# A change to a kernel

A Trainium2 kernel in Tile for eight cores. Each change is traced through the code before it is run; then its result is given, and at the end why.

## The inputs

From the reference program:

~~~python
D_MODEL = 1024
BATCH = 1
SEQ = 256
DEPTH = 2
GRID_W = 64
HEAD_DIM = 64
RMS_EPS = 1e-6
NEG_INF = -1e30
Q_BLOCK = 128
A_HEADS = 4
NA_ROWS_MAX = 8
NA_COLS = 16
B_HEADS = 4
DILATED_BRANCHES = ((128, 1), (512, 4), (2048, 16))
C_HEADS = 8
C_KV_HEADS = 2
ROPE_THETA = 10000.0
A_W = A_HEADS * HEAD_DIM
B_W = B_HEADS * HEAD_DIM
C_W = C_HEADS * HEAD_DIM
C_KV_W = C_KV_HEADS * HEAD_DIM
MIX_W = A_W + B_W + C_W
IN_SPLITS = (A_W, A_W, A_W, B_W, B_W, B_W, C_W, C_KV_W, C_KV_W)
IN_COLS = sum(IN_SPLITS)
N_GROUPS = 4
EXPERTS_PER_GROUP = 8
N_EXPERTS = N_GROUPS * EXPERTS_PER_GROUP
TOP_K_IN_GROUP = 2
D_EXPERT = 512
MOE_BLOCK = 256
kernel_name = "hybrid_na_dilated_gqa_hiermoe_encoder"
_drawn_inputs = setup_float32
def setup_float32(seed: int = 0) -> dict:
    key = jax.random.key(0)
    ks = jax.random.split(key, 16)
    f32 = jnp.float32
    nrm = jax.random.normal
    return {
        "x": nrm(ks[0], (BATCH, SEQ, D_MODEL), f32),
        "norm1_g": 1.0 + 0.05 * nrm(ks[1], (DEPTH, D_MODEL), f32),
        "w_in": nrm(ks[2], (DEPTH, D_MODEL, IN_COLS), f32) * D_MODEL ** -0.5,
        "qk_norm_g": 1.0 + 0.05 * nrm(ks[3], (DEPTH, 3, 2, HEAD_DIM), f32),
        "na_rpb": 0.1 * nrm(ks[4], (DEPTH, A_HEADS, 2 * NA_ROWS_MAX - 1, 2 * NA_COLS - 1), f32),
        "mix_norm_g": 1.0 + 0.05 * nrm(ks[5], (DEPTH, MIX_W), f32),
        "w_out": nrm(ks[6], (DEPTH, MIX_W, D_MODEL), f32) * MIX_W ** -0.5,
        "norm2_g": 1.0 + 0.05 * nrm(ks[7], (DEPTH, D_MODEL), f32),
        "w_router_group": nrm(ks[8], (DEPTH, D_MODEL, N_GROUPS), f32) * D_MODEL ** -0.5,
        "b_router_group": 0.01 * nrm(ks[9], (DEPTH, N_GROUPS), f32),
        "w_router_expert": nrm(ks[10], (DEPTH, D_MODEL, N_EXPERTS), f32) * D_MODEL ** -0.5,
        "b_router_expert": 0.01 * nrm(ks[11], (DEPTH, N_EXPERTS), f32),
        "w_gate": nrm(ks[12], (DEPTH, N_EXPERTS, D_MODEL, D_EXPERT), f32) * D_MODEL ** -0.5,
        "w_up": nrm(ks[13], (DEPTH, N_EXPERTS, D_MODEL, D_EXPERT), f32) * D_MODEL ** -0.5,
        "w_down": nrm(ks[14], (DEPTH, N_EXPERTS, D_EXPERT, D_MODEL), f32) * D_EXPERT ** -0.5,
    }
def setup_float32(seed=0):
    import zlib
    import numpy as np
    out = dict(_drawn_inputs(seed))
    spreads = {}
    factors = {'b_router_group': 5.938, 'b_router_expert': 3.823}
    for name, (base, spread) in spreads.items():
        noise = np.random.default_rng([zlib.crc32(name.encode()), seed]).standard_normal(out[name].shape)
        drawn = base * np.exp(spread * noise) if base else spread * noise
        out[name] = jnp.asarray(drawn.astype(out[name].dtype))
    for name, factor in factors.items():
        out[name] = (out[name] * factor).astype(out[name].dtype)
    return out
def setup_inputs():
    return {k: jnp.asarray(v).astype(jnp.bfloat16) for k, v in setup_float32(0).items()}
~~~

## The kernel

This version passes the check below. Parts that the changes do not touch are left out, as marked.

~~~python
import contextlib
import ml_dtypes
import numpy as np
import concourse.bass as bass
import concourse.tile as tile
from concourse import mybir
BF = mybir.dt.bfloat16
F32 = mybir.dt.float32
I32 = mybir.dt.int32
U32 = mybir.dt.uint32
ALU = mybir.AluOpType
ACT = mybir.ActivationFunctionType
X = mybir.AxisListType.X
ALLC = ("core_a", "core_b", "hbm")
GROUPS = [list(range(8))]
EPS = 1e-6
CAP = 64
def input_shard_spec():
    return {
        "x": (None, None, ALLC),
        "norm1_g": (None, ALLC),
        "norm2_g": (None, ALLC),
        "w_out": (None, None, ALLC),
        "w_router_group": (None, ALLC, None),
        "w_router_expert": (None, ALLC, None),
        "w_gate": (None, ALLC, None, None),
        "w_up": (None, ALLC, None, None),
        "w_down": (None, ALLC, None, None),
    }
def _pack(cols, dt):
    off, out, o = {}, [], 0
    for k, v in cols.items():
        off[k] = (o, v.shape[1])
        o += v.shape[1]
        out.append(np.broadcast_to(v, (128, v.shape[1])))
    return np.concatenate(out, 1).astype(dt), off
def _const_f32():
    p = np.arange(128)
    cols = {}
# ... lines 40 to 44 left out
    for j in range(2):
        t = 128 * j + p
        for ax, pos in enumerate((t // 64, t % 64)):
# ... lines 48 to 50 left out
            sin[:, j, ax, 1] = np.sin(ang)
    cols["cos"] = cos.reshape(128, 128)
    cols["sin"] = sin.reshape(128, 128)
    return _pack(cols, np.float32)
def _const_bf():
    p = np.arange(128)
    cols = {}
    cols["ident"] = np.eye(128)
    cols["tri"] = (p[:, None] < p[None, :]).astype(np.float32)
    cols["ones"] = np.ones((128, 128))
    cols["iota"] = np.arange(256.0)[None]
    return _pack(cols, ml_dtypes.bfloat16)
def _core_tables():
    p = np.arange(128)
    keys = np.arange(256)
    tabs = np.zeros((8, 128, 2, 512), np.float32)
    for core in range(8):
        for j in range(2):
            q = 128 * j + p
            if core < 4:
                c = q % 64
                st = np.clip(c - 8, 0, 48)
                kc = keys % 64
                ok = (kc[None] >= st[:, None]) & (kc[None] < st[:, None] + 16)
                b = np.where(ok, 0.0, -1e30)
            else:
                h = core - 4
                slope = 2.0 ** (-8.0 * (h + 1) / 4)
                d = np.abs(q[:, None] - keys[None])
                cnt = (d <= 64).astype(int) + ((d % 4 == 0) & (d <= 256)) + ((d % 16 == 0) & (d <= 1024))
                b = np.where(cnt > 0, -slope * d + np.log(np.maximum(cnt, 1)), -1e30)
            hi = b.astype(ml_dtypes.bfloat16).astype(np.float64)
            lo = np.where(b < -1e29, 0.0, b - hi)
            tabs[core, :, 0, j * 256:(j + 1) * 256] = hi
            tabs[core, :, 1, j * 256:(j + 1) * 256] = lo
    flip = np.zeros((8, 128, 128), np.float32)
    for core in range(4):
        for hh in range(2):
            for u in range(64):
                flip[core, 64 * hh + 63 - u, 64 * hh + u] = 1.0
    full = np.concatenate([tabs.reshape(8, 128, 1024), flip], 2).astype(ml_dtypes.bfloat16)
    iot = np.zeros((8, 128, 8), np.uint32)
    for core in range(8):
        iot[core, :, 0:4] = np.arange(4) + 4 * core
        iot[core, :, 4:8] = np.arange(4)
    return full, iot
def kernel(tc, ins, outs):
# ... lines 98 to 107 left out
    with contextlib.ExitStack() as ctx:
        const = ctx.enter_context(tc.sbuf_pool(name="const", bufs=1))
        wexp = ctx.enter_context(tc.sbuf_pool(name="wexp", bufs=5))
        wattn = ctx.enter_context(tc.sbuf_pool(name="wattn", bufs=2))
        ex = ctx.enter_context(tc.sbuf_pool(name="ex", bufs=1))
        sb = ctx.enter_context(tc.sbuf_pool(name="sb", bufs=1))
        sm = ctx.enter_context(tc.sbuf_pool(name="sm", bufs=1))
        psm = ctx.enter_context(tc.psum_pool(name="psm", bufs=4))
        psg = ctx.enter_context(tc.psum_pool(name="psg", bufs=2))
        pst = ctx.enter_context(tc.psum_pool(name="pst", bufs=2))
        def mmt(shape, dt=F32, name="mmt"):
            return psm.tile(shape, dt, tag="mm", name=name)
        def tt(shape, dt=F32, name="tt"):
            return pst.tile(shape, dt, tag="t", name=name)
        cf = const.tile([128, cf_np.shape[1]], F32, name="cf")
        cb = const.tile([128, cb_np.shape[1]], BF, name="cb")
        def CF(k):
            o, n = cf_off[k]
            return cf[:, o:o + n]
        def CB(k):
            o, n = cb_off[k]
            return cb[:, o:o + n]
        ident = CB("ident")
        xin = const.tile([128, 2, 128], BF, name="xin")
        nc.sync.dma_start(out=xin[:], in_=ins["x"][0].rearrange("(j p) c -> p j c", p=128))
        gnb = const.tile([128, 4], BF, name="gnb")
# ... lines 134 to 136 left out
        depth = 4
        def small(out, in_):
            small_q.append((out, in_))
        def flush(n=99):
            for o, i_ in small_q[:n]:
                nc.sync.dma_start(out=o, in_=i_)
            del small_q[:n]
        def bulk(out, in_):
            i = nc.sync.dma_start(out=out, in_=in_)
            if len(bulk_q) >= depth:
                tc.add_manual_dep(i.ins, bulk_q[-depth].ins.name,
                                  mybir.DependencyInfo(mybir.DependencyClass.Sync, mybir.DependencyReason.DATA), reason="pace")
            bulk_q.append(i)
            flush(1)
        win_t, wout_t, gqk_t, rp_t, wr_t, rb_t, g2_t = [], [], [], [], [], [], []
        def load_win(l):
            win = wattn.tile([128, 8, 384], BF, name="win", bufs=1)
            w = ins["w_in"][l].rearrange("(k p) n -> p k n", p=128)
            ab = (pid // 4) * 768 + (pid % 4) * 64
            starts = [ab, pid * 64 + 1536, ab + 256, (pid // 4) * 64 + 2048, ab + 512, (pid // 4) * 64 + 2176]
            for i, s in enumerate(starts):
                bulk(win[:, :, 64 * i:64 * i + 64], w[:, :, bass.ds(s, 64)])
            win_t.append(win)
        def load_small(l):
            gq = wattn.tile([128, 4, 64], BF, name="gq")
# ... lines 162 to 165 left out
            rp = wattn.tile([128, 2, 256], BF, name="rp")
# ... lines 167 to 172 left out
        def load_small2(l):
            wrb = wattn.tile([128, 36], BF, name="wrb")
# ... lines 175 to 177 left out
            rbb = wattn.tile([128, 40], BF, name="rbb")
# ... lines 179 to 182 left out
            g2 = wattn.tile([128, 128], BF, name="g2")
            small(g2[:], ins["norm2_g"][l:l + 1, :].broadcast_to([128, 128]))
            g2_t.append(g2)
        def load_wout(l):
            wo = wattn.tile([128, 8, 128], BF, name="wo")
            for s in range(2):
                bulk(wo[64 * s:64 * s + 64, :, :], ins["w_out"][l, 512 * s:512 * s + 512, :].rearrange("(r d) n -> d r n", d=64))
            wout_t.append(wo)
        wts = [[], []]
        def load_expert(l, e):
            wg = wexp.tile([128, 8, 512], BF, name="wg")
            wu = wexp.tile([128, 8, 512], BF, name="wu")
            wd = wexp.tile([128, 4, 1024], BF, name="wd")
            for src, dst in ((ins["w_gate"], wg), (ins["w_up"], wu), (ins["w_down"], wd)):
                kk = dst.shape[1]
                v = src[l, e].rearrange("(k p) n -> p k n", p=128)
                for hh in range(4):
                    ks = slice(hh * kk // 4, (hh + 1) * kk // 4)
                    bulk(dst[:, ks, :], v[:, ks, :])
            wts[l].append((wg, wu, wd))
        tab = const.tile([128, 1152], BF, name="tab")
        flip = tab[:, 1024:1152]
        iot = const.tile([128, 8], U32, name="iot")
        mg = const.tile([128, 2], BF, name="mg")
# ... lines 207 to 225 left out
        onec = const.tile([128, 1], F32, name="onec")
        nc.vector.memset(onec[:], 1.0 / 1024)
        blk = const.tile([128, 2], F32, name="blk")
# ... lines 229 to 231 left out
        nhalf = const.tile([128, 8], F32, name="nhalf")
        nc.vector.memset(nhalf[:], -0.5)
        gn = const.tile([128, 4], F32, name="gn")
        mgf = const.tile([128, 2], F32, name="mgf")
        hTall = ex.tile([128, 8, 256], BF, name="hTall")
        OTall = ex.tile([128, 8, 256], BF, name="OTall")
        h2all = ex.tile([128, 8, 256], BF, name="h2all")
        yrc = ex.tile([128, 8, 256], BF, name="yrc")
        lga = [ex.tile([128, 8, 82], F32, name="lga")] * 2
        s1a = [ex.tile([128, 8, 2], F32, name=f"s1a{l}") for l in range(2)]
        s2a = [ex.tile([128, 8, 4], F32, name=f"s2a{l}") for l in range(2)]
        oall = [hTall[:, 4 * j:4 * j + 4, :].rearrange("p a (b c) -> p (a b) c", b=2) for j in range(2)]
        shared = [hTall, OTall, h2all, yrc, lga[0], *s1a, *s2a]
        AG = "R p f -> S p R f"
        x2 = sb.tile([128, 2, 128], F32, name="x2")
        nc.gpsimd.tensor_copy(x2[:], xin[:])
        with tc.collective(replica_groups=GROUPS, shared_outs=[t[:] for t in shared], sems=16) as cc:
            sems = cc.sems
            def send(dst, src, sem):
                cc.remote_dma_broadcast_einops(dst, src, remote_sem=sem, repeat=AG)
            def recv(dst, sem):
                cc.wait_inc(sem, 16, acquire=[dst])
            def rsqrt(v, shape, name, bufs=1):
                r = sm.tile(shape, F32, name=name, bufs=bufs)
                n = int(np.prod(shape[1:]))
                nh = nhalf[:, 0:n]
                if len(shape) == 3:
                    nh = nh.rearrange("p (a b) -> p a b", a=shape[1])
                nc.gpsimd.tensor_tensor(r[:], v[:], nh, ALU.pow)
                return r
            x1T = None
            for l in range(2):
                S = sems[7 * l:7 * l + 7]
                xgT = sb.tile([128, 256], BF, name="xgT")
                xT = sb.tile([128, 256], F32, name="xT")
# ... lines 267 to 284 left out
                sq1 = sb.tile([128, 256], F32, name="sq1")
# ... lines 286 to 289 left out
                ss1 = sm.tile([128, 2], F32, name="ss1")
                nc.vector.tensor_copy(ss1[:], pss[:])
                send(s1a[l][:], ss1[:], S[1])
                if l == 1:
# ... lines 294 to 296 left out
                    x2 = sb.tile([128, 2, 128], F32, name="x2")
                    nc.scalar.copy(x2[:], ptx[:])
                gq = gqk_t[l]
                gcos = sb.tile([128, 2, 2, 64], F32, name="gcos")
                gsin = sb.tile([128, 2, 2, 64], F32, name="gsin")
                gs = sb.tile([128, 4, 64], F32, name="gs")
# ... lines 303 to 315 left out
                v1 = sm.tile([128, 2], F32, name="v1")
                nc.vector.tensor_reduce(v1[:], s1a[l][:].rearrange("p r j -> p j r"), X, ALU.add)
                nc.vector.tensor_scalar(v1[:], v1[:], EPS, None, ALU.add)
                ev1 = sm.tile([128, 2], F32, name="ev1")
                nc.vector.tensor_scalar(ev1[:], v1[:], EPS, None, ALU.mult)
                r1 = rsqrt(v1, [128, 2], "r1")
                qkT = sb.tile([128, 2, 2, 128], BF, name="qkT")
                V = sb.tile([128, 2, 128], BF, name="V")
                for j in range(2):
# ... lines 325 to 328 left out
                    sq = sm.tile([128, 4, 64], F32, name="sqp", tag="s1k", bufs=4)
                    nc.scalar.activation(sq[:].rearrange("p a b -> p (a b)"), pp[:, 0:256], ACT.Square)
                    ss4 = sm.tile([128, 4], F32, name="ss4", bufs=2)
                    nc.vector.tensor_reduce(ss4[:], sq[:], X, ALU.add)
                    r4v = sm.tile([128, 4], F32, name="r4v", bufs=2)
# ... lines 334 to 336 left out
                    un = sm.tile([128, 2, 2, 64], F32, name="un", tag="s1k", bufs=4)
                    nc.vector.tensor_tensor(un[:, :, 0, :], ppv[:, :, 0, :], gs[:, 0:4:2, :], ALU.mult)
                    ca = sm.tile([128, 2, 64], F32, name="ca", bufs=2)
                    nc.vector.tensor_tensor(ca[:], ppv[:, :, 1, :], gcos[:, j], ALU.mult)
                    cs = sm.tile([128, 2, 64], F32, name="cs", bufs=2)
# ... lines 342 to 347 left out
                    qk = sm.tile([128, 4, 64], BF, name="qk", bufs=2)
                    nc.vector.tensor_tensor(qk[:], un[:].rearrange("p q s d -> p (q s) d"),
                                            r4[:].unsqueeze(2).broadcast_to([128, 4, 64]), ALU.mult)
                    nc.scalar.activation(V[:, j, :], pp[:, 256:384], ACT.Copy, scale=r1[:, j:j + 1])
                    pq = tt([128, 2, 128], BF, name="pq")
                    for i in range(2):
                        nc.tensor.transpose(pq[:, i, :], qk[:].rearrange("p a b -> p (a b)")[:, 128 * i:128 * i + 128], ident)
                    nc.vector.tensor_copy(qkT[:, :, j, :], pq[:])
                if l == 0:
                    nc.gpsimd.tensor_copy(mgf[:], mg[:])
                sca = [psg.tile([128, 256], F32, name=f"scA{j}", tag="gu") for j in range(2)]
                scc = mmt([128, 512], name="scC")
                sc = [sca[0][:], sca[1][:], scc[:, 0:256], scc[:, 256:512]]
                for j in range(2):
                    nc.tensor.matmul(sc[j], lhsT=ident, rhs=tab[:, 256 * j:256 * j + 256], start=True, stop=False)
                    nc.tensor.matmul(sc[j], lhsT=flip, rhs=rp_t[l][:, j, :], start=False, stop=False)
                    nc.tensor.matmul(sc[j], lhsT=ident, rhs=tab[:, 512 + 256 * j:768 + 256 * j], start=False, stop=False)
                for s in range(2):
                    for j in range(2):
                        nc.tensor.matmul(sc[2 * s + j], lhsT=qkT[64 * s:64 * s + 64, 0, j, :],
                                         rhs=qkT[64 * s:64 * s + 64, 1].rearrange("p a b -> p (a b)"), start=(s == 1), stop=True)
                nm = sm.tile([128, 4], F32, name="nm")
                lsum = sm.tile([128, 4], F32, name="lsum")
                rl = sm.tile([128, 4], F32, name="rl")
                P = sb.tile([128, 4, 256], BF, name="P")
                PT = sb.tile([128, 2, 2, 2, 128], BF, name="PT")
                op = mmt([128, 256], name="op")
                for s in range(2):
                    for j in range(2):
                        i = 2 * s + j
                        nc.vector.tensor_reduce(nm[:, i:i + 1], sc[i], X, ALU.max, negate=True)
                        nc.scalar.activation(P[:, i, :], sc[i], ACT.Exp, bias=nm[:, i:i + 1],
                                             accum_out=lsum[:, i:i + 1])
                for s in range(2):
                    ptp = tt([128, 2, 2, 128], BF, name="ptp")
                    for j in range(2):
                        i = 2 * s + j
# ... lines 385 to 396 left out
                OT = sb.tile([128, 256], BF, name="OT")
                nc.vector.tensor_scalar(OT[:], op[:], mgf[:, l:l + 1], None, ALU.mult)
                sqo = sb.tile([128, 256], F32, name="sq1")
# ... lines 400 to 404 left out
                sso = sm.tile([128, 4], F32, name="sso")
# ... lines 406 to 409 left out
                gv_ = sm.tile([128, 2, 3], F32, name="gv")
# ... lines 411 to 425 left out
                x1 = sb.tile([128, 2, 128], F32, name="x1")
                ta = sm.tile([128, 2, 128], F32, name="ta", tag="s1k", bufs=4)
                tb = sm.tile([128, 2, 128], F32, name="tb", tag="s1k", bufs=4)
                h2u = sb.tile([128, 2, 128], BF, name="h2u")
                lgp = sm.tile([128, 2, 41], F32, name="lgp")
                junk = sm.tile([128, 128], F32, name="junk")
# ... lines 432 to 435 left out
                tcc = sm.tile([128, 2, 128], F32, name="tcc", tag="s1k", bufs=4)
# ... lines 437 to 445 left out
                x1T = sb.tile([128, 256], F32, name="x1T")
# ... lines 447 to 449 left out
                wrg = sm.tile([128, 40], F32, name="wrg")
# ... lines 451 to 460 left out
                if l == 0:
                    x1gT = sb.tile([128, 256], F32, name="x1gT")
# ... lines 463 to 466 left out
                v2 = sm.tile([128, 2], F32, name="v2")
                nc.vector.tensor_reduce(v2[:], lgv[:, :, 40, :], X, ALU.add)
                nc.vector.tensor_scalar(v2[:], v2[:], 1.0 / 1024, EPS, ALU.mult, ALU.add)
                r2 = rsqrt(v2, [128, 2], "r2")
                lgs = sm.tile([128, 2, 40], F32, name="lgs")
                nc.vector.tensor_reduce(lgs[:], lgv[:, :, 0:40, :], X, ALU.add)
                h2n = sb.tile([128, 2, 8, 128], BF, name="h2n")
                for j in range(2):
                    nc.scalar.activation(h2n[:, j], h2all[:, :, 128 * j:128 * j + 128], ACT.Copy, scale=r2[:, j:j + 1])
                lg = sm.tile([128, 2, 40], F32, name="lg")
                for j in range(2):
                    nc.vector.scalar_tensor_tensor(lg[:, j], lgs[:, j, 0:40], r2[:, j:j + 1], rb_t[l][:], ALU.mult, ALU.add)
                g8v = sm.tile([128, 2, 8], F32, name="g8v")
                g8i = sm.tile([128, 2, 8], U32, name="g8i")
                for j in range(2):
                    nc.vector.max(g8v[:, j], lg[:, j, 0:8])
                for j in range(2):
                    nc.vector.max_index(g8i[:, j], g8v[:, j], lg[:, j, 0:8])
                pen = sm.tile([128, 2, 4], F32, name="pen")
                nc.vector.tensor_tensor(pen[:], iot[:, 4:8].unsqueeze(1).broadcast_to([128, 2, 4]),
                                        g8i[:, :, 0:1].broadcast_to([128, 2, 4]), ALU.not_equal)
                em = sm.tile([128, 2, 4, 8], F32, name="em")
# ... lines 489 to 491 left out
                e8v = sm.tile([128, 2, 8], F32, name="e8v")
                e8i = sm.tile([128, 2, 8], U32, name="e8i")
# ... lines 494 to 497 left out
                eq = sm.tile([128, 2, 2, 4], F32, name="eq")
                nc.vector.tensor_tensor(eq[:], iot[:, 0:4].unsqueeze(1).unsqueeze(1).broadcast_to([128, 2, 2, 4]),
                                        e8i[:, :, 0:2].unsqueeze(3).broadcast_to([128, 2, 2, 4]), ALU.is_equal)
                M = sm.tile([128, 2, 4], BF, name="M")
                nc.vector.tensor_tensor(M[:], eq[:, :, 0], eq[:, :, 1], ALU.add)
                Mn = sm.tile([128, 2, 4], BF, name="Mn")
                nc.vector.tensor_scalar(Mn[:], M[:], 1.0, 1024.0, ALU.subtract, ALU.mult)
                pr = tt([128, 3, 4], name="pr")
                nc.tensor.matmul(pr[:, 0], lhsT=CB("tri"), rhs=M[:, 0], start=True, stop=False)
                nc.tensor.matmul(pr[:, 0], lhsT=ident, rhs=Mn[:, 0], start=False, stop=True)
                nc.tensor.matmul(pr[:, 1], lhsT=CB("tri"), rhs=M[:, 1], start=True, stop=False)
                nc.tensor.matmul(pr[:, 1], lhsT=CB("ones"), rhs=M[:, 0], start=False, stop=False)
                nc.tensor.matmul(pr[:, 1], lhsT=ident, rhs=Mn[:, 1], start=False, stop=True)
                for j in range(2):
                    nc.tensor.matmul(pr[:, 2], lhsT=CB("ones"), rhs=M[:, j], start=(j == 0), stop=(j == 1))
                rk = sb.tile([128, 3, 4], F32, name="rk")
                nc.vector.tensor_copy(rk[:], pr[:])
                cnt = sb.tile([128, 5], I32, name="cnt")
                def onehot(dst, es, b):
                    n = len(range(4)[es])
                    nc.vector.tensor_tensor(dst, CB("iota")[:, 64 * b:64 * b + 64].unsqueeze(1).unsqueeze(1).broadcast_to([128, 2, n, 64]),
                                            rk[:, 0:2, es].unsqueeze(3).broadcast_to([128, 2, n, 64]), ALU.is_equal)
                O1 = sb.tile([128, 2, 4, 64], BF, name="O1")
                for hf in range(2):
                    es = slice(2 * hf, 2 * hf + 2)
                    onehot(O1[:, :, es, :], es, 0)
                ngm = sm.tile([128, 2], F32, name="ngm")
                nc.gpsimd.tensor_scalar(ngm[:], g8v[:, :, 0], -1.0, None, ALU.mult)
                gex = sm.tile([128, 2, 4], F32, name="gex")
                gsum = sm.tile([128, 2], F32, name="gsum")
                for j in range(2):
                    nc.scalar.activation(gex[:, j], lg[:, j, 0:4], ACT.Exp, bias=ngm[:, j:j + 1], accum_out=gsum[:, j:j + 1])
                dl = sm.tile([128, 2], F32, name="dl")
                nc.gpsimd.tensor_tensor(dl[:], e8v[:, :, 1], e8v[:, :, 0], ALU.subtract)
                ed = sm.tile([128, 2], F32, name="ed")
                nc.scalar.activation(ed[:], dl[:], ACT.Exp)
                den = sm.tile([128, 2], F32, name="den")
                nc.vector.scalar_tensor_tensor(den[:], ed[:], 1.0, gsum[:], ALU.add, ALU.mult)
                nc.vector.tensor_scalar(den[:], den[:], 2.0, None, ALU.mult)
                ww = sm.tile([128, 2, 2], F32, name="ww")
                nc.vector.reciprocal(ww[:, :, 0], den[:])
                nc.vector.tensor_tensor(ww[:, :, 1], ww[:, :, 0], ed[:], ALU.mult)
                wq = sm.tile([128, 2, 2, 4], F32, name="wq")
                nc.vector.tensor_tensor(wq[:], eq[:], ww[:].unsqueeze(3).broadcast_to([128, 2, 2, 4]), ALU.mult)
                W = sb.tile([128, 2, 4], F32, name="W")
                nc.vector.tensor_tensor(W[:], wq[:, :, 0], wq[:, :, 1], ALU.add)
                Whl = sb.tile([128, 2, 4, 2], BF, name="Whl")
                nc.vector.tensor_copy(Whl[:, :, :, 0], W[:])
                nc.vector.tensor_tensor(Whl[:, :, :, 1], W[:], Whl[:, :, :, 0], ALU.subtract)
                nc.vector.tensor_copy(cnt[:, 0:4], rk[:, 2, :])
                nc.vector.tensor_reduce(cnt[:, 4:5], rk[:, 2, :], X, ALU.max)
                def gather(pgx, ov, name):
                    for R in range(8):
                        for j in range(2):
                            nc.tensor.matmul(pgx[:, R, :], lhsT=h2n[:, j, R, :], rhs=ov(j),
                                             start=(j == 0), stop=(j == 1))
                    xg = sb.tile([128, 8, 64], BF, name=name)
                    return xg
                def scatter_tabs(psx, psw, ov, e):
                    for j in range(2):
                        for n in range(2):
                            nc.tensor.transpose(psx[64 * n:64 * n + 64, j, :], ov(j), ident)
                    for n in range(2):
                        for j in range(2):
                            nc.tensor.matmul(psw[64 * n:64 * n + 64, :], lhsT=ov(j), rhs=Whl[:, j, e, :],
                                             start=(j == 0), stop=(j == 1), skip_group_check=True)
                def gate_up(e, xg):
                    wg, wu, _ = wts[l][e]
                    gu = psg.tile([128, 2, 2, 2, 64], F32, name="gu", tag="gu")
                    for half in range(2):
                        for gi, wt in enumerate((wg, wu)):
                            for f2 in range(2):
                                ft = 2 * half + f2
                                for k in range(8):
                                    nc.tensor.matmul(gu[:, half, gi, f2, :], lhsT=wt[:, k, 128 * ft:128 * ft + 128],
                                                     rhs=xg[:, k, :], start=(k == 0), stop=(k == 7))
                    hh = sm.tile([128, 4, 64], BF, name="hh", bufs=2)
                    for half in range(2):
                        th = sm.tile([128, 2, 64], F32, name="th", bufs=2)
                        nc.scalar.activation(th[:], gu[:, half, 0], ACT.Tanh, scale=0.5)
                        sg = sm.tile([128, 2, 64], F32, name="sg", bufs=2)
                        nc.vector.scalar_tensor_tensor(sg[:], th[:], 1.0, gu[:, half, 0], ALU.add, ALU.mult)
                        nc.vector.tensor_tensor(hh[:, 2 * half:2 * half + 2, :], sg[:], gu[:, half, 1], ALU.mult)
                    return hh
                def down(e, hh, ws):
                    wd = wts[l][e][2]
                    py = tt([128, 512], name="py")
                    for ft in range(4):
                        for n in range(2):
                            nc.tensor.matmul(py[64 * n:64 * n + 64, :], lhsT=hh[:, ft, :], rhs=wd[:, ft, 512 * n:512 * n + 512],
                                             start=(ft == 0), stop=(ft == 3), skip_group_check=True)
                    yb = sm.tile([128, 512], BF, name="yb", bufs=2)
                    if e % 2 == 0:
                        nc.scalar.activation(yb[:], py[:], ACT.Copy, scale=ws)
                    else:
                        nc.vector.tensor_scalar(yb[:], py[:], ws, None, ALU.mult)
                    return yb
                xgs = []
                for e in range(4):
                    pgx = mmt([128, 8, 64], name="pgx")
                    xg = gather(pgx, lambda j: O1[:, j, e, :], f"xg{e}")
                    if e % 2 == 0:
                        nc.scalar.copy(xg[:], pgx[:])
                    else:
                        nc.vector.tensor_copy(xg[:], pgx[:])
                    xgs.append(xg)
                hhs = [gate_up(0, xgs[0])]
                Sc = sb.tile([128, 4, 2, 128], BF, name="Sc")
                Ws = sb.tile([128, 4], F32, name="Ws")
                ys = None
                for e in range(4):
                    if e < 3:
                        hhs.append(gate_up(e + 1, xgs[e + 1]))
                    if e == 0:
                        psw = tt([128, 4, 2], name="psw")
                        for e2 in range(2):
                            psx = tt([128, 2, 2, 128], BF, name="psx")
                            for ei in range(2):
                                scatter_tabs(psx[:, ei], psw[:, 2 * e2 + ei, :], lambda j: O1[:, j, 2 * e2 + ei, :], 2 * e2 + ei)
                            nc.vector.tensor_copy(Sc[:, 2 * e2:2 * e2 + 2], psx[:])
                        nc.vector.tensor_reduce(Ws[:], psw[:], X, ALU.add)
                    yb = down(e, hhs[e], Ws[:, e:e + 1])
                    if ys is None:
                        ys = [mmt([128, 512], name=f"ys{i}") for i in range(4)]
                    for j in range(2):
                        for n in range(2):
                            nc.tensor.matmul(ys[2 * j + n][:], lhsT=Sc[64 * n:64 * n + 64, e, j, :], rhs=yb[64 * n:64 * n + 64, :],
                                             start=(e == 0), stop=(e == 3))
                def extra(e, b):
                    Ox = sm.tile([128, 2, 1, 64], BF, name="Ox")
                    onehot(Ox[:], slice(e, e + 1), b)
                    pgx = tt([128, 8, 64], name="pgxx")
                    xg = gather(pgx, lambda j: Ox[:, j, 0, :], "xgx")
                    nc.vector.tensor_copy(xg[:], pgx[:])
                    hh = gate_up(e, xg)
                    psx = tt([128, 2, 128], BF, name="psxx")
                    Scx = sm.tile([128, 2, 128], BF, name="Scx")
                    for j in range(2):
                        for n in range(2):
                            nc.tensor.transpose(psx[64 * n:64 * n + 64, j, :], Ox[:, j, 0, :], ident)
                    nc.vector.tensor_copy(Scx[:], psx[:])
                    psw = tt([128, 2], name="pswx")
                    for n in range(2):
                        for j in range(2):
                            nc.tensor.matmul(psw[64 * n:64 * n + 64, :], lhsT=Ox[:, j, 0, :], rhs=Whl[:, j, e, :],
                                             start=(j == 0), stop=(j == 1), skip_group_check=True)
                    Wx = sm.tile([128, 1], F32, name="Wx")
                    nc.vector.tensor_reduce(Wx[:], psw[:], X, ALU.add)
                    yb = down(e, hh, Wx[:])
                    for j in range(2):
                        for n in range(2):
                            nc.tensor.matmul(ys[2 * j + n][:], lhsT=Scx[64 * n:64 * n + 64, j, :], rhs=yb[64 * n:64 * n + 64, :],
                                             start=False, stop=True, skip_group_check=True)
                mx = nc.values_load(cnt[0:1, 4:5], min_val=0, max_val=256)
                with tc.If(mx > CAP):
                    for e in range(4):
                        ce = nc.values_load(cnt[0:1, e:e + 1], min_val=0, max_val=256)
                        with tc.If(ce > CAP):
                            extra(e, 1)
                            with tc.If(ce > 2 * CAP):
                                extra(e, 2)
                                extra(e, 3)
                yT = sb.tile([128, 8, 2, 128], BF, name="yT")
                for j in range(2):
                    nc.vector.tensor_copy(yT[:, 0:4, j, :], ys[2 * j][:].rearrange("p (s c) -> p s c", s=4))
                    nc.scalar.copy(yT[:, 4:8, j, :], ys[2 * j + 1][:].rearrange("p (s c) -> p s c", s=4))
                cc.remote_dma_broadcast_einops(yrc[:], yT[:].rearrange("p s j c -> p (s j c)"), remote_sem=S[6],
                                               rearrange="R p (S f) -> S p R f")
                if l == 0:
                    for e in range(1, 4):
                        load_expert(1, e)
                recv(yrc[:], S[6])
                if l == 1:
                    ob = sb.tile([128, 2, 128], BF, name="ob")
                    for j in range(2):
                        pxo = mmt([128, 128], name="pxo")
                        for R in range(8):
                            nc.tensor.matmul(pxo[:], lhsT=ident, rhs=yrc[:, R, 128 * j:128 * j + 128], start=(R == 0), stop=(R == 7))
# ... lines 676 to 682 left out
~~~

## The check

Each version is built for the chip and then run in the instruction-level simulator with its race detector on. The run must end, and the outputs must be finite and agree with the reference within bounds. A version can fail by a data race, a semaphore race, a deadlock, NaN or inf, wrong values, a read of memory that it has not written, or a refusal by the build. The simulator fills memory that was never written with NaN and refuses most reads of bytes that still belong to an earlier tile. Tile gives a tile its slot at its first write; tiles of one tag take their slots in the order in which the code first writes them, while other ready work may be reordered; a deadlock over slots is found when the kernel is built.

## Change 1, to the kernel above

~~~diff
--- before.py
+++ after.py
@@ -14,7 +14,7 @@
 ALLC = ("core_a", "core_b", "hbm")
 GROUPS = [list(range(8))]
 EPS = 1e-6
-CAP = 64
+CAP = 96
 def input_shard_spec():
     return {
         "x": (None, None, ALLC),
@@ -58,7 +58,7 @@
     cols["ident"] = np.eye(128)
     cols["tri"] = (p[:, None] < p[None, :]).astype(np.float32)
     cols["ones"] = np.ones((128, 128))
-    cols["iota"] = np.arange(256.0)[None]
+    cols["iota"] = np.arange(288.0)[None]
     return _pack(cols, ml_dtypes.bfloat16)
 def _core_tables():
     p = np.arange(128)
@@ -113,8 +113,11 @@
         sb = ctx.enter_context(tc.sbuf_pool(name="sb", bufs=1))
         sm = ctx.enter_context(tc.sbuf_pool(name="sm", bufs=1))
         psm = ctx.enter_context(tc.psum_pool(name="psm", bufs=4))
-        psg = ctx.enter_context(tc.psum_pool(name="psg", bufs=2))
+        psg = ctx.enter_context(tc.psum_pool(name="psg", bufs=1))
         pst = ctx.enter_context(tc.psum_pool(name="pst", bufs=2))
+        gub = [psg.tile([128, 2, 2, CAP], F32, name=f"gub{i}") for i in range(2)]
+        for g in gub:
+            nc.vector.memset(g[:], 0.0)
         def mmt(shape, dt=F32, name="mmt"):
             return psm.tile(shape, dt, tag="mm", name=name)
         def tt(shape, dt=F32, name="tt"):
@@ -355,7 +358,7 @@
                     nc.vector.tensor_copy(qkT[:, :, j, :], pq[:])
                 if l == 0:
                     nc.gpsimd.tensor_copy(mgf[:], mg[:])
-                sca = [psg.tile([128, 256], F32, name=f"scA{j}", tag="gu") for j in range(2)]
+                sca = [mmt([128, 256], name=f"scA{j}") for j in range(2)]
                 scc = mmt([128, 512], name="scC")
                 sc = [sca[0][:], sca[1][:], scc[:, 0:256], scc[:, 256:512]]
                 for j in range(2):
@@ -369,8 +372,9 @@
                 nm = sm.tile([128, 4], F32, name="nm")
                 lsum = sm.tile([128, 4], F32, name="lsum")
                 rl = sm.tile([128, 4], F32, name="rl")
-                P = sb.tile([128, 4, 256], BF, name="P")
-                PT = sb.tile([128, 2, 2, 2, 128], BF, name="PT")
+                PP = sb.tile([128, 2048], BF, name="PP", tag="A4")
+                P = PP[:, 0:1024].rearrange("p (a b) -> p a b", a=4)
+                PT = PP[:, 1024:2048].rearrange("p (a b c d) -> p a b c d", a=2, b=2, c=2)
                 op = mmt([128, 256], name="op")
                 for s in range(2):
                     for j in range(2):
@@ -470,7 +474,8 @@
                 r2 = rsqrt(v2, [128, 2], "r2")
                 lgs = sm.tile([128, 2, 40], F32, name="lgs")
                 nc.vector.tensor_reduce(lgs[:], lgv[:, :, 0:40, :], X, ALU.add)
-                h2n = sb.tile([128, 2, 8, 128], BF, name="h2n")
+                h2nt = sb.tile([128, 2048], BF, name="h2n", tag="A4")
+                h2n = h2nt[:].rearrange("p (j r c) -> p j r c", j=2, r=8)
                 for j in range(2):
                     nc.scalar.activation(h2n[:, j], h2all[:, :, 128 * j:128 * j + 128], ACT.Copy, scale=r2[:, j:j + 1])
                 lg = sm.tile([128, 2, 40], F32, name="lg")
@@ -503,24 +508,26 @@
                 Mn = sm.tile([128, 2, 4], BF, name="Mn")
                 nc.vector.tensor_scalar(Mn[:], M[:], 1.0, 1024.0, ALU.subtract, ALU.mult)
                 pr = tt([128, 3, 4], name="pr")
+                for j in range(2):
+                    nc.tensor.matmul(pr[:, 2], lhsT=CB("ones"), rhs=M[:, j], start=(j == 0), stop=(j == 1))
                 nc.tensor.matmul(pr[:, 0], lhsT=CB("tri"), rhs=M[:, 0], start=True, stop=False)
                 nc.tensor.matmul(pr[:, 0], lhsT=ident, rhs=Mn[:, 0], start=False, stop=True)
                 nc.tensor.matmul(pr[:, 1], lhsT=CB("tri"), rhs=M[:, 1], start=True, stop=False)
                 nc.tensor.matmul(pr[:, 1], lhsT=CB("ones"), rhs=M[:, 0], start=False, stop=False)
                 nc.tensor.matmul(pr[:, 1], lhsT=ident, rhs=Mn[:, 1], start=False, stop=True)
-                for j in range(2):
-                    nc.tensor.matmul(pr[:, 2], lhsT=CB("ones"), rhs=M[:, j], start=(j == 0), stop=(j == 1))
                 rk = sb.tile([128, 3, 4], F32, name="rk")
                 nc.vector.tensor_copy(rk[:], pr[:])
-                cnt = sb.tile([128, 5], I32, name="cnt")
-                def onehot(dst, es, b):
+                cnt = sb.tile([128, 8], I32, name="cnt")
+                def onehot(dst, es, o, w):
                     n = len(range(4)[es])
-                    nc.vector.tensor_tensor(dst, CB("iota")[:, 64 * b:64 * b + 64].unsqueeze(1).unsqueeze(1).broadcast_to([128, 2, n, 64]),
-                                            rk[:, 0:2, es].unsqueeze(3).broadcast_to([128, 2, n, 64]), ALU.is_equal)
-                O1 = sb.tile([128, 2, 4, 64], BF, name="O1")
-                for hf in range(2):
-                    es = slice(2 * hf, 2 * hf + 2)
-                    onehot(O1[:, :, es, :], es, 0)
+                    nc.vector.tensor_tensor(dst, CB("iota")[:, o:o + w].unsqueeze(1).unsqueeze(1).broadcast_to([128, 2, n, w]),
+                                            rk[:, 0:2, es].unsqueeze(3).broadcast_to([128, 2, n, w]), ALU.is_equal)
+                O1 = sb.tile([128, 2, 4, CAP], BF, name="O1")
+                onehot(O1[:, :, 0:1, :], slice(0, 1), 0, CAP)
+                nc.vector.tensor_reduce(cnt[:, 4:5], rk[:, 2, :], X, ALU.max)
+                onehot(O1[:, :, 1:2, :], slice(1, 2), 0, CAP)
+                nc.vector.tensor_scalar(cnt[:, 5:6], cnt[:, 4:5], 1, CAP, ALU.max, ALU.min)
+                onehot(O1[:, :, 2:4, :], slice(2, 4), 0, CAP)
                 ngm = sm.tile([128, 2], F32, name="ngm")
                 nc.gpsimd.tensor_scalar(ngm[:], g8v[:, :, 0], -1.0, None, ALU.mult)
                 gex = sm.tile([128, 2, 4], F32, name="gex")
@@ -545,14 +552,11 @@
                 nc.vector.tensor_copy(Whl[:, :, :, 0], W[:])
                 nc.vector.tensor_tensor(Whl[:, :, :, 1], W[:], Whl[:, :, :, 0], ALU.subtract)
                 nc.vector.tensor_copy(cnt[:, 0:4], rk[:, 2, :])
-                nc.vector.tensor_reduce(cnt[:, 4:5], rk[:, 2, :], X, ALU.max)
-                def gather(pgx, ov, name):
-                    for R in range(8):
+                def gather(pgx, ov, h):
+                    for R in range(4 * h, 4 * h + 4):
                         for j in range(2):
-                            nc.tensor.matmul(pgx[:, R, :], lhsT=h2n[:, j, R, :], rhs=ov(j),
+                            nc.tensor.matmul(pgx[:, R - 4 * h, :], lhsT=h2n[:, j, R, :], rhs=ov(j),
                                              start=(j == 0), stop=(j == 1))
-                    xg = sb.tile([128, 8, 64], BF, name=name)
-                    return xg
                 def scatter_tabs(psx, psw, ov, e):
                     for j in range(2):
                         for n in range(2):
@@ -561,30 +565,34 @@
                         for j in range(2):
                             nc.tensor.matmul(psw[64 * n:64 * n + 64, :], lhsT=ov(j), rhs=Whl[:, j, e, :],
                                              start=(j == 0), stop=(j == 1), skip_group_check=True)
-                def gate_up(e, xg):
+                def gate_up(e, xg, w, hb):
                     wg, wu, _ = wts[l][e]
-                    gu = psg.tile([128, 2, 2, 2, 64], F32, name="gu", tag="gu")
+                    hh = sm.tile([128, 4, w], BF, name=f"hh{w}", bufs=hb)
                     for half in range(2):
+                        gu = gub[half]
                         for gi, wt in enumerate((wg, wu)):
                             for f2 in range(2):
                                 ft = 2 * half + f2
                                 for k in range(8):
-                                    nc.tensor.matmul(gu[:, half, gi, f2, :], lhsT=wt[:, k, 128 * ft:128 * ft + 128],
-                                                     rhs=xg[:, k, :], start=(k == 0), stop=(k == 7))
-                    hh = sm.tile([128, 4, 64], BF, name="hh", bufs=2)
-                    for half in range(2):
-                        th = sm.tile([128, 2, 64], F32, name="th", bufs=2)
-                        nc.scalar.activation(th[:], gu[:, half, 0], ACT.Tanh, scale=0.5)
-                        sg = sm.tile([128, 2, 64], F32, name="sg", bufs=2)
-                        nc.vector.scalar_tensor_tensor(sg[:], th[:], 1.0, gu[:, half, 0], ALU.add, ALU.mult)
-                        nc.vector.tensor_tensor(hh[:, 2 * half:2 * half + 2, :], sg[:], gu[:, half, 1], ALU.mult)
+                                    lw = wt[:, k, 128 * ft:128 * ft + 128]
+                                    if w == CAP:
+                                        with tc.issue_after(mv.ins):
+                                            nc.tensor.matmul(gu[:, gi, f2, :].shape_from_register(shp), lhsT=lw,
+                                                             rhs=xg[:, k, :].shape_from_register(shp), start=(k == 0), stop=(k == 7))
+                                    else:
+                                        nc.tensor.matmul(gu[:, gi, f2, 0:w], lhsT=lw, rhs=xg[:, k, :], start=(k == 0), stop=(k == 7))
+                        th = sm.tile([128, 2, CAP], F32, name="th", bufs=2)
+                        nc.scalar.activation(th[:, :, 0:w], gu[:, 0, :, 0:w], ACT.Tanh, scale=0.5)
+                        sg = sm.tile([128, 2, CAP], F32, name="sg", bufs=2)
+                        nc.vector.scalar_tensor_tensor(sg[:, :, 0:w], th[:, :, 0:w], 1.0, gu[:, 0, :, 0:w], ALU.add, ALU.mult)
+                        nc.vector.tensor_tensor(hh[:, 2 * half:2 * half + 2, :], sg[:, :, 0:w], gu[:, 1, :, 0:w], ALU.mult)
                     return hh
                 def down(e, hh, ws):
                     wd = wts[l][e][2]
                     py = tt([128, 512], name="py")
                     for ft in range(4):
                         for n in range(2):
-                            nc.tensor.matmul(py[64 * n:64 * n + 64, :], lhsT=hh[:, ft, :], rhs=wd[:, ft, 512 * n:512 * n + 512],
+                            nc.tensor.matmul(py[64 * n:64 * n + 64, :], lhsT=hh[:, ft, 0:64], rhs=wd[:, ft, 512 * n:512 * n + 512],
                                              start=(ft == 0), stop=(ft == 3), skip_group_check=True)
                     yb = sm.tile([128, 512], BF, name="yb", bufs=2)
                     if e % 2 == 0:
@@ -593,43 +601,77 @@
                         nc.vector.tensor_scalar(yb[:], py[:], ws, None, ALU.mult)
                     return yb
                 xgs = []
+                xga = sb.tile([128, 32 * CAP], BF, name="xga", tag="B6")
                 for e in range(4):
-                    pgx = mmt([128, 8, 64], name="pgx")
-                    xg = gather(pgx, lambda j: O1[:, j, e, :], f"xg{e}")
-                    if e % 2 == 0:
-                        nc.scalar.copy(xg[:], pgx[:])
-                    else:
-                        nc.vector.tensor_copy(xg[:], pgx[:])
+                    xg = xga[:, 8 * CAP * e:8 * CAP * e + 8 * CAP].rearrange("p (r c) -> p r c", r=8)
+                    for h in range(2):
+                        pgx = mmt([128, 4, CAP], name="pgx")
+                        gather(pgx, lambda j: O1[:, j, e, :], h)
+                        if h == 0:
+                            nc.vector.tensor_copy(xg[:, 0:4, :], pgx[:])
+                        else:
+                            nc.scalar.copy(xg[:, 4:8, :], pgx[:])
                     xgs.append(xg)
-                hhs = [gate_up(0, xgs[0])]
-                Sc = sb.tile([128, 4, 2, 128], BF, name="Sc")
-                Ws = sb.tile([128, 4], F32, name="Ws")
+                    if e == 0:
+                        n_max = nc.tensor.value_load(cnt[0:1, 5:6], min_val=1, max_val=CAP)
+                        shp = nc.tensor.shape_register(l)
+                        mv = nc.tensor.move_shape([shp], [[(1, n_max)]])
+                hhs = [gate_up(0, xgs[0], CAP, 4)]
+                Sc = sb.tile([128, 5, 2, 128], BF, name="Sc")
+                Ws = sb.tile([128, 5], F32, name="Ws")
                 ys = None
                 for e in range(4):
                     if e < 3:
-                        hhs.append(gate_up(e + 1, xgs[e + 1]))
+                        hhs.append(gate_up(e + 1, xgs[e + 1], CAP, 4))
                     if e == 0:
-                        psw = tt([128, 4, 2], name="psw")
+                        psw = tt([128, 5, 2], name="psw")
                         for e2 in range(2):
                             psx = tt([128, 2, 2, 128], BF, name="psx")
                             for ei in range(2):
-                                scatter_tabs(psx[:, ei], psw[:, 2 * e2 + ei, :], lambda j: O1[:, j, 2 * e2 + ei, :], 2 * e2 + ei)
+                                scatter_tabs(psx[:, ei], psw[:, 2 * e2 + ei, :], lambda j: O1[:, j, 2 * e2 + ei, 0:64], 2 * e2 + ei)
                             nc.vector.tensor_copy(Sc[:, 2 * e2:2 * e2 + 2], psx[:])
+                        psx = tt([128, 2, 128], BF, name="psx")
+                        for j in range(2):
+                            for ei in range(4):
+                                nc.tensor.transpose(psx[32 * ei:32 * ei + 32, j, :], O1[:, j, ei, 64:96], ident)
+                        for ei in range(4):
+                            for j in range(2):
+                                nc.tensor.matmul(psw[32 * ei:32 * ei + 32, 4, :], lhsT=O1[:, j, ei, 64:96], rhs=Whl[:, j, ei, :],
+                                                 start=(j == 0), stop=(j == 1), skip_group_check=True)
+                        nc.vector.tensor_copy(Sc[:, 4], psx[:])
                         nc.vector.tensor_reduce(Ws[:], psw[:], X, ALU.add)
                     yb = down(e, hhs[e], Ws[:, e:e + 1])
                     if ys is None:
                         ys = [mmt([128, 512], name=f"ys{i}") for i in range(4)]
+                    if e == 3:
+                        yb2 = sm.tile([128, 2, 512], BF, name="yb2")
+                        for n in range(2):
+                            py = tt([128, 512], name="pyo")
+                            for ft in range(4):
+                                for ei in range(4):
+                                    nc.tensor.matmul(py[32 * ei:32 * ei + 32, :], lhsT=hhs[ei][:, ft, 64:96],
+                                                     rhs=wts[l][ei][2][:, ft, 512 * n:512 * n + 512],
+                                                     start=(ft == 0), stop=(ft == 3), skip_group_check=True)
+                            if n == 0:
+                                nc.scalar.activation(yb2[:, n], py[:], ACT.Copy, scale=Ws[:, 4:5])
+                            else:
+                                nc.vector.tensor_scalar(yb2[:, n], py[:], Ws[:, 4:5], None, ALU.mult)
                     for j in range(2):
                         for n in range(2):
                             nc.tensor.matmul(ys[2 * j + n][:], lhsT=Sc[64 * n:64 * n + 64, e, j, :], rhs=yb[64 * n:64 * n + 64, :],
-                                             start=(e == 0), stop=(e == 3))
+                                             start=(e == 0), stop=False)
+                for n in range(2):
+                    for j in range(2):
+                        nc.tensor.matmul(ys[2 * j + n][:], lhsT=Sc[:, 4, j, :], rhs=yb2[:, n], start=False, stop=True)
                 def extra(e, b):
                     Ox = sm.tile([128, 2, 1, 64], BF, name="Ox")
-                    onehot(Ox[:], slice(e, e + 1), b)
-                    pgx = tt([128, 8, 64], name="pgxx")
-                    xg = gather(pgx, lambda j: Ox[:, j, 0, :], "xgx")
-                    nc.vector.tensor_copy(xg[:], pgx[:])
-                    hh = gate_up(e, xg)
+                    onehot(Ox[:], slice(e, e + 1), CAP + 64 * b, 64)
+                    xg = sm.tile([128, 8, 64], BF, name="xgx")
+                    for h in range(2):
+                        pgx = tt([128, 4, 64], name="pgxx")
+                        gather(pgx, lambda j: Ox[:, j, 0, :], h)
+                        nc.vector.tensor_copy(xg[:, 4 * h:4 * h + 4, :], pgx[:])
+                    hh = gate_up(e, xg, 64, 1)
                     psx = tt([128, 2, 128], BF, name="psxx")
                     Scx = sm.tile([128, 2, 128], BF, name="Scx")
                     for j in range(2):
@@ -649,19 +691,20 @@
                             nc.tensor.matmul(ys[2 * j + n][:], lhsT=Scx[64 * n:64 * n + 64, j, :], rhs=yb[64 * n:64 * n + 64, :],
                                              start=False, stop=True, skip_group_check=True)
                 mx = nc.values_load(cnt[0:1, 4:5], min_val=0, max_val=256)
-                with tc.If(mx > CAP):
+                with tc.If(mx > CAP, preferred_fallthrough_block=False):
                     for e in range(4):
                         ce = nc.values_load(cnt[0:1, e:e + 1], min_val=0, max_val=256)
-                        with tc.If(ce > CAP):
-                            extra(e, 1)
-                            with tc.If(ce > 2 * CAP):
+                        with tc.If(ce > CAP, preferred_fallthrough_block=False):
+                            extra(e, 0)
+                            with tc.If(ce > CAP + 64, preferred_fallthrough_block=False):
+                                extra(e, 1)
                                 extra(e, 2)
-                                extra(e, 3)
-                yT = sb.tile([128, 8, 2, 128], BF, name="yT")
+                yTt = sb.tile([128, 32 * CAP], BF, name="yT", tag="B6")
+                yT = yTt[:, 0:2048].rearrange("p (s j c) -> p s j c", s=8, j=2)
                 for j in range(2):
                     nc.vector.tensor_copy(yT[:, 0:4, j, :], ys[2 * j][:].rearrange("p (s c) -> p s c", s=4))
                     nc.scalar.copy(yT[:, 4:8, j, :], ys[2 * j + 1][:].rearrange("p (s c) -> p s c", s=4))
-                cc.remote_dma_broadcast_einops(yrc[:], yT[:].rearrange("p s j c -> p (s j c)"), remote_sem=S[6],
+                cc.remote_dma_broadcast_einops(yrc[:], yTt[:, 0:2048], remote_sem=S[6],
                                                rearrange="R p (S f) -> S p R f")
                 if l == 0:
                     for e in range(1, 4):
~~~

### Trace

1. The hunks in order.
 - `CAP` goes 64→96 and `iota` 256→288 columns (bf16).
 - `psg` becomes `bufs=1` with two fixed tiles `gub0`, `gub1` of [128,2,2,96] F32, memset once.
 - `scA0`, `scA1` move to tag "mm".
 - P and PT become halves of `PP`; `PP` and `h2n` share tag "A4".
 - `pr[:, 2]` is issued first, `cnt` has 8 columns, `onehot` takes (offset, width), and `O1` is 96 wide.
 - `cnt[:, 4:5]` moves up; `cnt[:, 5:6]` is new.
 - `gather` works by halves of 4 R. `gate_up` uses `gub[half]` and a register-held column count.
 - `xga` and `yT` share tag "B6".
 - `Sc`, `Ws`, `psw` gain a fifth entry for slots 64..95 of four experts, with new `pyo` and `yb2`.
 - `extra` uses offsets 96+64b. The Ifs gain a fallthrough option. The send reads `yTt[:, 0:2048]`.

2. PSUM banks. One `gub` tile is 2·2·96·4 = 1536 bytes, one bank; two names make two banks. With `psm` 4 and `pst` 2 the total is 8. `pgx` [128,4,96] F32 is also 1536 bytes. `pyo` and `ys` are 2048. All fit.

3. Tag "mm". First writes in code order are scA0, scA1, scC, op: four tiles for four slots. Could op starve? It needs a slot after the earlier `pp`-type tiles are drained; none of the four needs a fifth "mm" tile before its release, because `ptp` is from tag "t". Later, eight `pgx` tiles each end at a copy, then four `ys` tiles take all slots until `yT`; `extra` uses only tag "t", `gub` and these `ys` tiles. Closed on the printed lines; the omitted ones may also use "mm".

4. Tag "t". In e == 0 the first writes are psx0, psw, psx1, psx2. psx0 is freed by `tensor_copy(Sc[:, 0:2])`, psx1 by the next copy. psw stays live until the `Ws` reduce, after `psw[..., 4, :]`. Does psx2 wait on psw? Slots come from the free pool, and psx1's slot is free after its copy. psx2 takes it. Then `py`, and in e == 3 `py`, `pyo`, `pyo`, each drained by an activation or `tensor_scalar`. No cycle.

5. "A4". Layer 0: PP written by Exp and the PT copies, read by the PV matmuls, then h2n, read by `gather` and `extra`; layer 1 repeats. PP is dead before h2n's first write. Only slicing of P and PT occurs in the printed lines; some uses are left out. "B6": xga's last reader is `gate_up(3, ...)`, before the `yT` copies; `extra` reads its own `xgx`. `yT` columns 2048..3071 are not written, and the send reads only 0:2048. Layer 1's xga waits for layer 0's send to release `yT`, which comes well before. Closed.

6. Register shapes. `cnt[:, 4:5]` is the maximum of the counts and `cnt[:, 5:6]` is that clipped to 1..96. `rk[:, 2]` is ready because `rk` copies all of `pr`. The `pr` reorder leaves each group start-to-stop contiguous, so a start that clears the bank's bits harms no open group. `value_load` and `move_shape` sit on TensorE after expert 0's gather; `issue_after(mv.ins)` places each dynamic matmul behind the move. Layers use registers 0 and 1.

7. Stale columns. With n_max = 40, say, the matmuls write columns 0..39 of each `gu[:, gi, f2, :]`, while Tanh reads 0:96. Are 40..95 ever-written? `nc.vector.memset(g[:], 0.0)` covers the whole [2,2,96], so the first read sees zero, and later reads see finite older products. The Trainium skill's PSUM page states that a first matmul clears bits, not data. Garbage in `hh[:, :, 40:96]` is then multiplied by `Ws`, which is zero for slots with no token, and `Sc` is zero there too. Finite times zero is zero. This closes the NaN and wrong-value questions.

8. Four (gi, f2) groups share a `gub` bank. Each runs k = 0..7 to completion before the next start. Reads by ScalarE and VectorE come after all four, and Tile serialises the next expert's matmul against them on that bank. Closed.

9. Slots 64..95. Transposes put `O1[:, j, ei, 64:96]` at `psx[32*ei:32*ei+32, j, :]`; starts 0, 32, 64, 96 are legal column tiles and all 128 partitions are written. `psw[32*ei.., 4, :]` has M = 32, one quadrant each. In `pyo` the order is ft outside, ei inside, so four groups are open together in one bank. The Trainium skill's PSUM page makes groups in different quadrants independent, and start at ft 0 clears only its own quadrant. The rows 32ei+s agree among `Sc[:, 4]`, `Ws[:, 4:5]` and `yb2`. `ys[2j+n]` takes half n from `yb2[:, n]`. Correct.

10. Row tiles on `ys`. A 64-row matmul into a `ys` bank is followed by a full 128-row one from `Sc[:, 4]`. Could they collide? The full one occupies the same rows, so it cannot stream beside the half-row one, and matmuls complete in order per the TensorE page. All starts are at e == 0 and the last stop follows `yb2`; `extra` adds with start False. Closed.

11. Overflow coverage. `extra` b = 0,1,2 gives offsets 96, 160, 224 with 64 slots; the last ends at 287. bf16 integers above 256 round, but ranks never exceed 255, and unselected tokens are negative. Thresholds 96 and 160 match. `hh64` has its own tag, so the four `hh96` stay live for `pyo`. `hh96` has 4 buffers for 4 live tiles. Operands in `gate_up` keep one PSUM input per VectorE instruction.

12. SBUF bytes per partition, 32-byte padded, printed tiles only, after the change.
 - const: about 5952. wexp: 5·24576 = 122880. wattn: 14208. ex: 19392.
 - sb: 27328 (A4 4096, B6 6144, Sc 2560, O1 1536 and the rest).
 - sm: about 22912 (hh96 3072, hh64 512, th and sg 1536 each, yb and yb2 2048 each, s1k 4096 and the rest).
 - Sum: about 212672, against about 208 KiB.
 
 The change in bytes: cb +64, A4 −4096, O1 +512, xg/xgx/yT −2048, Sc +512, hh +2560, th +512, sg +512, yb2 +2048, net +576. The printed sum fits by about 320 bytes; unprinted small tiles count too, so the total cannot be formed. Space remains an open risk: the older version had only about 896 bytes by the same sum.

13. Weighing. No printed line gives a race, cycle, unwritten read or wrong value. The main residual risk is SBUF space (a build refusal), then the builder's handling of the register-shaped matmuls. The riskiest new access is Tanh reading `gu[:, 0, :, 0:w]` past n_max, closed by `nc.vector.memset(g[:], 0.0)` with the zero `Ws` and `Sc`. The forecast is a pass.

Verdict before the run: it passes the check (chance of passing: 73 in 100).

### Result

The version passed the check.

## Why change 1 passed

A near version was refused by the build:

~~~text
ValueError: Not enough space for pool "sm" with 22.40625 kb per partition, max_allocated=0 in MemoryType.SB. There was 14.53125 kb per partition left
Pool allocated at kernel.py:132
~~~

From that version to this one:

~~~diff
--- before.py
+++ after.py
@@ -373,6 +373,7 @@
                 lsum = sm.tile([128, 4], F32, name="lsum")
                 rl = sm.tile([128, 4], F32, name="rl")
-                P = sb.tile([128, 4, 256], BF, name="P")
-                PT = sb.tile([128, 2, 2, 2, 128], BF, name="PT")
+                PP = sb.tile([128, 2048], BF, name="PP", tag="A4")
+                P = PP[:, 0:1024].rearrange("p (a b) -> p a b", a=4)
+                PT = PP[:, 1024:2048].rearrange("p (a b c d) -> p a b c d", a=2, b=2, c=2)
                 op = mmt([128, 256], name="op")
                 for s in range(2):
@@ -474,5 +475,6 @@
                 lgs = sm.tile([128, 2, 40], F32, name="lgs")
                 nc.vector.tensor_reduce(lgs[:], lgv[:, :, 0:40, :], X, ALU.add)
-                h2n = sb.tile([128, 2, 8, 128], BF, name="h2n")
+                h2nt = sb.tile([128, 2048], BF, name="h2n", tag="A4")
+                h2n = h2nt[:].rearrange("p (j r c) -> p j r c", j=2, r=8)
                 for j in range(2):
                     nc.scalar.activation(h2n[:, j], h2all[:, :, 128 * j:128 * j + 128], ACT.Copy, scale=r2[:, j:j + 1])
@@ -600,6 +602,7 @@
                     return yb
                 xgs = []
+                xga = sb.tile([128, 32 * CAP], BF, name="xga", tag="B6")
                 for e in range(4):
-                    xg = sb.tile([128, 8, CAP], BF, name=f"xg{e}")
+                    xg = xga[:, 8 * CAP * e:8 * CAP * e + 8 * CAP].rearrange("p (r c) -> p r c", r=8)
                     for h in range(2):
                         pgx = mmt([128, 4, CAP], name="pgx")
@@ -697,9 +700,10 @@
                                 extra(e, 1)
                                 extra(e, 2)
-                yT = sb.tile([128, 8, 2, 128], BF, name="yT")
+                yTt = sb.tile([128, 32 * CAP], BF, name="yT", tag="B6")
+                yT = yTt[:, 0:2048].rearrange("p (s j c) -> p s j c", s=8, j=2)
                 for j in range(2):
                     nc.vector.tensor_copy(yT[:, 0:4, j, :], ys[2 * j][:].rearrange("p (s c) -> p s c", s=4))
                     nc.scalar.copy(yT[:, 4:8, j, :], ys[2 * j + 1][:].rearrange("p (s c) -> p s c", s=4))
-                cc.remote_dma_broadcast_einops(yrc[:], yT[:].rearrange("p s j c -> p (s j c)"), remote_sem=S[6],
+                cc.remote_dma_broadcast_einops(yrc[:], yTt[:, 0:2048], remote_sem=S[6],
                                                rearrange="R p (S f) -> S p R f")
                 if l == 0:
~~~

The easiest place to break was SBUF space. The near version failed there: pool "sm" needed 22.40625 KiB with 14.53125 KiB left, short by 7.875 KiB, or 8064 bytes per partition.

The four hunks recover it. `P` (2048), `PT` (2048) and `h2n` (4096) took 8192 bytes; two tiles of tag "A4" share one slot of 4096. Four `xg` tiles of 1536 and `yT` of 4096 took 10240; `xga` and `yT` under "B6" share 6144. Each pair saves 4096, 8192 together, so "sm" fits with 128 bytes to spare. Either pair alone falls short.

Sharing is sound because the lifetimes do not overlap in the printed code. `h2n` comes after the attention that used `PP`. `yT` is written after the last `gate_up` that reads `xga`, and `extra` has its own `xgx`. With `bufs=1`, Tile makes the later tile wait for the earlier release. The send reads `yTt[:, 0:2048]`, exactly what the copies fill.

The columns past `n_max` that Tanh reads hold the zeros of `nc.vector.memset(g[:], 0.0)` or older finite products, and meet zero weights. The deciding rule, that all pools must fit one partition, comes from the message; slot sharing by tag comes from Tile.

On a chip. No chip run of this version is shown, and a pass in the simulator leaves that open.

The trace in hindsight. The forecast was right. Step 5 decided the safety of the sharing; step 12 saw the space risk but left it open. In step 12, "sb: 27328" and the net +576 are right. Its "sm: about 22912", given under "printed tiles only", is 64 bytes too high: the printed tiles of that pool add up to 22848, and 64 bytes is what two buffers of `r4`, whose allocation is not printed, would take. By printed tiles alone "about 212672" is 212608, "about 320 bytes" about 384, and the older "896 bytes" about 960. The message gives 22944 bytes for "sm", so tiles in left-out lines take 96 bytes of it. The real spare, from the message and the four hunks, is 128 bytes. The pass settles the open doubts on space and on the builder taking register-shaped matmuls. Steps 3, 5 and 12 rested partly on left-out lines.

To carry over. When tiles grow in a nearly full SBUF, subtract the bytes saved by each shared tag from the shortfall the build reports, and check that the earlier tile's last reader precedes the later tile's first write.
